# A change to a kernel

A Trainium2 kernel in Tile. Each change is traced through the code before it is run; then its result is given, and at the end why.

## The inputs

From the reference program:

~~~python
D_MODEL = 1024
BATCH = 1
SEQ = 512
DEPTH = 1
CHUNK = 64
MAX_STREAM_CHUNKS = 64
POOL_WINDOWS = (2, 4, 8, 16)
POOL_GROUPS = len(POOL_WINDOWS)
D_POOL = D_MODEL // 2
POOL_GW = D_POOL // POOL_GROUPS
D_CONV = D_MODEL // 2
CONV_WIDTH = 31
N_HEADS = 8
QK_NOPE = 64
QK_ROPE = 32
V_HEAD = 64
Q_LORA = 384
KV_LORA = 256
ROPE_THETA = 10000.0
Q_BLOCK = 128
N_BRANCH = 3
OFF_CONV = D_POOL
OFF_Q = OFF_CONV + 2 * D_CONV
OFF_KV = OFF_Q + Q_LORA
OFF_KR = OFF_KV + KV_LORA
OFF_GATE = OFF_KR + QK_ROPE
D_IN = OFF_GATE + N_BRANCH * D_MODEL
IN_SPLITS = (OFF_CONV, OFF_Q, OFF_KV, OFF_KR, OFF_GATE)
N_EXPERTS = 16
N_GROUPS = 4
EXPERTS_PER_GROUP = N_EXPERTS // N_GROUPS
TOPK_GROUPS = 1
TOP_K = 2
D_EXPERT = 512
MOE_BLOCK = 128
D_PLE = 256
DEEPNORM_ALPHA = (2 * DEPTH) ** 0.25
DEEPNORM_BETA = (8 * DEPTH) ** -0.25
LN_EPS = 1e-5
RMS_EPS = 1e-6
kernel_name = 'hybrid_pool_conv_mla_moe_deepnorm'
~~~

## The kernel

This version passes the check below. Parts that the changes do not touch are left out, as marked.

~~~python
# ... lines 1 to 5 stand in the diff
from concourse import mybir
from concourse._compat import with_exitstack
from concourse.masks import make_identity
F32 = mybir.dt.float32
F32R = mybir.dt.float32r
BF = mybir.dt.bfloat16
I32 = mybir.dt.int32
AF = mybir.ActivationFunctionType
OP = mybir.AluOpType
AX = mybir.AxisListType
PSUM = bass.MemoryType.PSUM
DRAM = bass.MemoryType.DRAM
P = 128
T = 512
D = 1024
KD = D // P
NT = T // P
NH = 8
E = 16
F = 512
CW = 31
ALPHA = 2.0 ** 0.25
LN_EPS = 1e-5
RMS_EPS = 1e-6
OFF_CONV = 512
OFF_Q = 1536
OFF_GATE = 2208
# ... lines 33 to 46 stand in the diff
def trunk_kernel(ctx: ExitStack, tc: tile.TileContext, a, out, dbg=None):
    nc = tc.nc
    dbg = dbg or {}
    def pool(stack, name, side="left", **kw):
        return stack.enter_context(tc.tile_pool(name=name, bufs=1, side=side, reuse_waits="tile", **kw))
    const = pool(ctx, "const")
    small = pool(ctx, "small")
    ring = pool(ctx, "ring")
    psum = pool(ctx, "psum", space=PSUM)
    dram = pool(ctx, "dram", space=DRAM)
    mix, mrg, late, late2 = ExitStack(), ExitStack(), ExitStack(), ExitStack()
    pers = pool(ctx, "pers")
    gen = pool(mix, "gen")
    right = pool(mrg, "right", side="right")
    h_d = dram.tile([T, D], F32, name="h_d")
    h1_d = dram.tile([T, D], F32, name="h1_d")
    mg_d = dram.tile([D, T], F32, name="mg_d")
    th_d = dram.tile([D, T], F32, name="th_d")
    acc_d = dram.tile([T + P, D], F32, name="acc_d")
    def unit(name, shape, dt=F32R):
        return gen.tile([P] + list(shape), dt, name=name, tag="u", bufs=NU)
    def punit(name, shape, dt=F32R):
        return pers.tile([P] + list(shape), dt, name=name, tag="v", bufs=NV)
    def runit(name, shape, dt=F32R):
        return right.tile([P] + list(shape), dt, name=name, tag="r", bufs=NR)
    def wide(name, n=T, dt=F32):
        return gen.tile([P, n], dt, name=name, tag="s", bufs=NS)
    def keep2k(name, n=T, dt=F32):
        return gen.tile([P, n], dt, name=name, tag="zc", bufs=6)
    def tiny(name, n, bufs=3, dt=F32):
        return small.tile([P, n], dt, name=name, bufs=bufs)
    def acc(name):
        return psum.tile([P, 512], F32, name=name, tag="acc", bufs=4)
    def trp(name, dt=F32):
        return psum.tile([P, 512], dt, name=name, tag="tr", bufs=2)
    def rows(v, i0, n):
        return bass.AP(tensor=v.tensor, offset=v.offset + i0 * P, ap=[[P, n], [1, P]])
    def bcast(v, off, n):
        return bass.AP(tensor=v.tensor, offset=v.offset + off, ap=[[0, P], [1, n]])
    def tok(v, tt, n, w):
        return bass.AP(tensor=v.tensor, offset=v.offset + tt * P * w, ap=[[w, P], [1, n]])
    def wsrc(v, off, ld, nk, ncol):
        return bass.AP(tensor=v.tensor, offset=v.offset + off, ap=[[ld, P], [P * ld, nk], [1, ncol]])
    def split(raw, hi, lo, scale=None):
        if scale is None:
            nc.scalar.activation(hi, raw, AF.Copy)
            nc.vector.tensor_tensor(out=lo, in0=raw, in1=hi.bitcast(F32), op=OP.subtract)
        else:
            nc.scalar.activation(hi, raw, AF.Copy, scale=scale)
            nc.vector.scalar_tensor_tensor(out=lo, in0=raw, scalar=scale, in1=hi.bitcast(F32),
                                           op0=OP.mult, op1=OP.subtract)
    def mm3(o, lhs, rhs, first, last):
        nc.tensor.matmul(o, lhs[0], rhs[0], start=first, stop=False)
        nc.tensor.matmul(o, lhs[0], rhs[1], start=False, stop=False)
        nc.tensor.matmul(o, lhs[1], rhs[0], start=False, stop=last)
    ALL = slice(None)
    def pair(hl, *idx):
        return hl[0][idx], hl[1][idx]
    chunks = []
# ... lines 106 to 120 stand in the diff
        nc.sync.dma_start(raw, wsrc(a[name], off, ld, nk, ncol))
        raws.append(raw)
    def emit_chunk():
        i = emitted[0]
        emitted[0] += 1
        key, alloc, gains = chunks[i][0], chunks[i][6], chunks[i][7]
        while len(raws) <= i:
# ... lines 128 to 134 stand in the diff
            for k in range(nk):
                split(raw[:, k, :], hl[0][:, k, :], hl[1][:, k, :], vcol(*gains[k]))
# ... lines 137 to 145 stand in the diff
        return gen.tile([P, D], BF, name="jk", tag="fa", bufs=1)[:, :n]
    def layer_stats(x, n):
        s1 = tiny("s1", 1)
        jk = junk(n)
        nc.scalar.activation(jk, x, AF.Copy, accum_out=s1)
        nm = tiny("nm", 1)
        nc.vector.tensor_scalar(nm, s1, -1.0 / n, None, op0=OP.mult)
        s2 = tiny("s2", 1)
        jk = junk(n)
        nc.scalar.activation(jk, x, AF.Square, bias=nm, accum_out=s2)
        ve = tiny("ve", 1)
        nc.vector.tensor_scalar(ve, s2, 1.0 / n, LN_EPS, op0=OP.mult, op1=OP.add)
        rs = tiny("rs", 1)
        nc.gpsimd.tensor_tensor(out=rs, in0=ve, in1=mhalf[:, :1], op=OP.pow)
        return nm, rs
    def layer_norm(x, g, b, parts=1):
        nm, rs = layer_stats(x, D)
        w = D // parts
        nc.vector.scalar_tensor_tensor(out=x[:, :w], in0=x[:, :w], scalar=nm, in1=g[:, :w], op0=OP.add, op1=OP.mult)
        for i in range(parts):
            c = sl(i, w)
            if i:
                nc.vector.scalar_tensor_tensor(out=x[:, c], in0=x[:, c], scalar=nm, in1=g[:, c],
                                               op0=OP.add, op1=OP.mult)
            nc.vector.scalar_tensor_tensor(out=x[:, c], in0=x[:, c], scalar=rs, in1=b[:, c],
                                           op0=OP.mult, op1=OP.add)
    def load_gb(g, b, alloc):
        r = []
        for n, v in (("lng", g), ("lnb", b)):
            t = alloc(n, [D], F32)
            nc.sync.dma_start(t, bcast(v, 0, D))
            r.append(t)
        return r
# ... lines 179 to 188 left out
    for tt in range(1, NT):
        load_x(tt)
    ident = const.tile([P, P], F32, name="ident")
    make_identity(nc, ident)
    mhalf = const.tile([P, 8], F32, name="mhalf")
# ... lines 194 to 199 left out
    for q in range(4):
        want(("lq", q), "w_in", OFF_Q + 2 * q * P * D_IN, D_IN, 2, 384,
             alloc=lambda nk, nc_: [punit(f"wlq{s}", [nk, nc_]) for s in range(2)])
    for q in range(3):
        want(("lk", q), "w_in", OFF_Q + 384 + 3 * q * P * D_IN, D_IN, min(3, KD - 3 * q), 288,
             alloc=lambda nk, nc_: [runit(f"wlk{s}", [nk, nc_]) for s in range(2)])
# ... lines 206 to 211 left out
    def want_gates(br, proj):
        for m in range(KD):
            want(("gl", br, m), "w_in", OFF_GATE + br * D + P * m, D_IN, KD, P)
            if proj and m % 2 == 0:
                want(("pj", br, m // 2), proj, P * m, D, 4, 256)
    want_qkv(0)
    want(("pw",), "pool_w", 0, P, 4, P)
    want_gates(0, "pool_proj")
    want_qkv(1)
    want_gates(1, None)
# ... lines 222 to 238 stand in the diff
        return hl[0][k // 2][:, k % 2, cols], hl[1][k // 2][:, k % 2, cols]
    def transpose_split(src, tt, hl):
        for q in range(4):
            pp = trp("tp")
            for k in range(2):
                nc.tensor.transpose(pp[:, sl(k)], src[:, sl(2 * q + k)], ident)
            split(pp[:, :256].rearrange("p (k c) -> p k c", k=2), hl[0][q][:, :, sl(tt)], hl[1][q][:, :, sl(tt)])
    hT = new_T("hT", unit)
    for tt in range(NT):
# ... lines 248 to 257 left out
    first = {}
    for key in (("ca", 0), ("cg", 0), ("ca", 1)):
        first[key] = (acc("c0"), take(key))
    for half in range(2):
        for ps, w in first.values():
# ... lines 263 to 268 left out
        nc.sync.dma_start(vr[o:o + n, :], rows(a[name], 0, n))
        vo[name] = o
        o += n
    nvec = o
# ... lines 273 to 288 stand in the diff
    nc.vector.tensor_scalar(dw[:, :, :CW], pd[:, :128].rearrange("p (m c) -> p m c", m=4)[:, :, :CW],
                            0.5, None, op0=OP.mult)
    def vcol(name, i, half=False):
        c = vo[name] + i
        return (vhalf if half else vec)[:, c:c + 1]
    def conv_tile(key):
        if key in first:
            return first[key][0]
        ps = acc("c1")
        w_in_tile(ps, take(key))
        return ps
    for m in range(4):
        pa = conv_tile(("ca", m))
        pg = conv_tile(("cg", m))
        th = wide("th")
        nc.scalar.activation(th, pg, AF.Tanh, scale=0.5)
# ... lines 305 to 321 left out
        for _ in range(n):
            next(tap_it, None)
    def conv_norm():
        nrm = []
        for tt in range(NT):
            pp = trp("cn")
            for m in range(4):
                nc.tensor.transpose(pp[:, sl(m)], cvs[m][:, sl(tt)], ident)
            nm, rs = layer_stats(pp, T)
# ... lines 331 to 335 left out
        hl = [[unit(f"cvh{s}{q}", [2, T]) for q in range(2)] for s in range(2)]
        for m in range(4):
            pp = trp("cb")
            for tt in range(NT):
                nc.tensor.transpose(pp[:, sl(tt)], nrm[tt][:, sl(m)], ident)
            th = wide("th")
            nc.scalar.activation(th, pp, AF.Tanh, scale=vcol("conv_ln_g", m, True), bias=vcol("conv_ln_b", m, True))
            uh = wide("uh")
            nc.scalar.activation(uh, pp, AF.Identity, scale=vcol("conv_ln_g", m, True),
                                 bias=vcol("conv_ln_b", m, True))
# ... lines 346 to 369 stand in the diff
        if lag:
# ... lines 371 to 378 stand in the diff
    nc.vector.tensor_scalar(sin2[:, :, 1, :], cs[:, 1], -1.0, None, op0=OP.mult)
    def rope(o, x, tt, n):
        c = cos2[:, tt:tt + 1]
        s = sin2[:, tt:tt + 1]
# ... lines 383 to 402 stand in the diff
        for k in range(KD):
            mm3(pq[:, :384], kT_of(hT, k, sl(tt)), pair(wlq[k // 2], ALL, k % 2, ALL), k == 0, k == KD - 1)
        for k in range(KD):
            mm3(pk[:, :288], kT_of(hT, k, sl(tt)), pair(wlk[k // 3], ALL, k % 3, ALL), k == 0, k == KD - 1)
        ss = tiny("ss", 2)
# ... lines 408 to 412 left out
        rr = tiny("rr2", 2)
# ... lines 414 to 426 left out
    for tt in range(NT):
# ... lines 428 to 451 left out
        ps = acc("pg")
# ... lines 453 to 455 left out
        ps = acc("pu")
# ... lines 457 to 493 left out
        for tt in range(NT):
# ... lines 495 to 507 left out
        nk = 2 * qp + 2
# ... lines 509 to 514 left out
            ps = psum.tile([P, 512], F32, name="sc", tag="sc", bufs=2)
# ... lines 516 to 535 left out
        po = psum.tile([P, 512], F32, name="po", tag="sc", bufs=2)
# ... lines 537 to 550 left out
        ps = acc("gl")
        w_in_tile(ps, take(("gl", br, m)))
        th = wide("th")
        nc.scalar.activation(th, ps, AF.Tanh, scale=0.5, bias=vcol("b_gate", br * KD + m, True))
        return th
    wp = {}
# ... lines 557 to 559 left out
        py = acc("y")
# ... lines 561 to 572 left out
        th = gate(0, m)
# ... lines 574 to 578 left out
    for m in range(KD):
        th = gate(1, m)
# ... lines 581 to 583 left out
    for m in range(KD):
        th = gate(2, m)
# ... lines 586 to 591 left out
    for m in range(KD):
        th = wide("thc")
        nc.gpsimd.dma_start(th, th_d[sl(m), :])
        project(1, m, lambda s, k: cvh[s][k // 2][:, k % 2, :], th, True)
        hi, lo = kT_of(mT, m, ALL)
        nc.scalar.activation(hi, th, AF.Copy, scale=0.5)
# ... lines 598 to 603 stand in the diff
    def lunit(name, shape, dt=F32R):
        return lateA.tile([P] + list(shape), dt, name=name, bufs=1)
    def wide(name, n=T, dt=F32):
        return moe.tile([P, n], dt, name=name, tag="s", bufs=4)
    def junk(n):
# ... lines 609 to 631 stand in the diff
    nc.gpsimd.memset(tri, 1.0)
    nc.gpsimd.affine_select(out=tri, in_=tri, compare_op=OP.is_gt, fill=0.0, base=0, pattern=[[1, P]],
                            channel_multiplier=-1)
    ones = rt("ones", P, dt=BF)
    nc.gpsimd.memset(ones, 1.0)
    tokid = rt("tokid", NT)
    nc.gpsimd.iota(tokid, pattern=[[P, NT]], base=-T, channel_multiplier=1, allow_small_or_imprecise_dtypes=True)
    slotf = rt("slotf", P)
# ... lines 640 to 655 stand in the diff
            mm3(ps[n, tt], kT_of(mT, 2 * q + k, sl(tt)), pair(w, ALL, k, ALL), q == 0 and k == 0, q == 3 and k == 1)
    def w_out_done(n, tt):
        hr = h1[tt][:, sl(n, 512)]
        nc.vector.scalar_tensor_tensor(out=hr, in0=hr, scalar=ALPHA, in1=ps[n, tt], op0=OP.mult, op1=OP.add)
    for tt in range(NT):
        ps[0, tt] = acc("wo")
    for q in range(4):
# ... lines 663 to 670 stand in the diff
            nc.tensor.transpose(pp[:, sl(tt)], pt[tt // 2][:, tt % 2, sl(k)], ident)
# ... lines 672 to 719 stand in the diff
    s4 = sel.rearrange("p t (g e) -> p (t g) e", e=4)
    pr6 = rt("pr6", NT * 4, 6)
    nc.vector.tensor_tensor(out=pr6[:, :, 0:3], in0=s4[:, :, 0:3], in1=s4[:, :, 1:4], op=OP.add)
    nc.vector.tensor_tensor(out=pr6[:, :, 3:5], in0=s4[:, :, 0:2], in1=s4[:, :, 2:4], op=OP.add)
    nc.vector.tensor_tensor(out=pr6[:, :, 5:6], in0=s4[:, :, 0:1], in1=s4[:, :, 3:4], op=OP.add)
    gs = rt("gs", NT, 4)
    nc.vector.tensor_reduce(out=gs.rearrange("p t g -> p (t g)"), in_=pr6, axis=AX.X, op=OP.max)
    def first_max(v, n, name, o=None):
        mx = rt(name + "m", NT)
        nc.vector.tensor_reduce(out=mx, in_=v, axis=AX.X, op=OP.max)
        if o is None:
            o = rt(name, NT, n)
        nc.vector.tensor_tensor(out=o, in0=v, in1=mx[:, :, None].to_broadcast([P, NT, n]), op=OP.is_equal)
        nc.vector.tensor_tensor(out=o, in0=o, in1=desc[:, None, :n].to_broadcast([P, NT, n]), op=OP.mult)
        nc.vector.tensor_reduce(out=mx, in_=o, axis=AX.X, op=OP.max)
# ... lines 735 to 748 stand in the diff
    first_max(selm, E, "oh0", oh[0])
    selm2 = rt("selm2", NT, E)
    nc.vector.scalar_tensor_tensor(out=selm2, in0=oh[0], scalar=-2e30, in1=selm, op0=OP.mult, op1=OP.add)
    first_max(selm2, E, "oh1", oh[1])
    ohb = rt("ohb", NT, E, dt=BF)
    nc.vector.tensor_tensor(out=ohb, in0=oh[0], in1=oh[1], op=OP.add)
    pps = trp("pos")
    for tt in range(NT):
# ... lines 757 to 762 stand in the diff
        nc.vector.tensor_tensor(out=tmpa, in0=aff, in1=oh[c], op=OP.mult)
        nc.vector.tensor_reduce(out=wts[:, :, c], in_=tmpa, axis=AX.X, op=OP.add)
    wsum = rt("wsum", NT)
    nc.vector.tensor_reduce(out=wsum, in_=wts, axis=AX.X, op=OP.add)
    nc.vector.reciprocal(wsum, wsum)
    nc.vector.tensor_tensor(out=wts, in0=wts, in1=wsum[:, :, None].to_broadcast([P, NT, 2]), op=OP.mult)
    for c in range(2):
        nc.vector.tensor_tensor(out=rv[c][:, :, 0, :], in0=oh[c], in1=tokid[:, :, None].to_broadcast([P, NT, E]),
                                op=OP.mult)
        nc.vector.tensor_tensor(out=rv[c][:, :, 1, :], in0=oh[c], in1=wts[:, :, c:c + 1].to_broadcast([P, NT, E]),
                                op=OP.mult)
    pos = rt("pos", NT, E)
# ... lines 775 to 781 stand in the diff
        nc.vector.tensor_reduce(out=pk_[:, :, c], in_=tmp, axis=AX.X, op=OP.add)
# ... lines 783 to 790 stand in the diff
    sv = rt("sv", 3, E)
    nc.vector.tensor_copy(sv.rearrange("p a e -> p (a e)"), pslot[:, :48])
    sif = rt("sif", E)
    nc.vector.tensor_scalar(sif, sv[:, 2, :], -1.0, 1.0, op0=OP.mult, op1=OP.add)
# ... lines 795 to 800 stand in the diff
    over = rt("over", E)
    nc.vector.tensor_scalar(over, pcn[:, :E], 128.0, None, op0=OP.is_gt)
    for j in (2, 3):
        nc.vector.scalar_tensor_tensor(out=over, in0=pcn[:, :E], scalar=128.0 * j, in1=over, op0=OP.is_gt, op1=OP.add)
    nov = rt("nov", 1)
# ... lines 806 to 820 stand in the diff
            pp = trp("tx")
            for k in range(4):
                nc.tensor.transpose(pp[:, sl(k)], xg[:, sl(4 * q + k)], ident)
            split(pp.rearrange("p (k c) -> p k c", k=4), xe[0][:, sl(q, 4), :], xe[1][:, sl(q, 4), :])
        return xe
    def up_proj(xe, w_up, up, count):
# ... lines 827 to 890 stand in the diff
    def extra_block(i, cum, cume, eid, lane):
        def st(n, *s, dt=F32):
            return moe.tile([P] + list(s), dt, name=n, tag="x" + n, bufs=1)
# ... lines 894 to 906 left out
        pslot = trp("slot")
        for c in range(2):
            for tt in range(NT):
                hit = st("hit", E)
                nc.vector.tensor_tensor(out=hit, in0=oh[c][:, tt, :], in1=es, op=OP.mult)
                rv = st("rvx", 3)
# ... lines 913 to 917 left out
                av = st("av", P)
                nc.vector.tensor_scalar(av, slotf, sp, None, op0=OP.is_equal)
                nc.tensor.matmul(pslot[:, :3], av, rv, start=(c == 0 and tt == 0), stop=(c == 1 and tt == NT - 1))
        sx = st("sx", 3)
# ... lines 922 to 924 left out
        nc.vector.scalar_tensor_tensor(out=sf, in0=sf, scalar=trash, in1=sx[:, 0:1], op0=OP.mult, op1=OP.add)
        si = st("si", 1, dt=I32)
        nc.vector.tensor_scalar(si, sf, float(T), None, op0=OP.add)
        bu = st("bu", 1)
        nc.vector.tensor_scalar(bu, er[:, 0:1], float(D), lane, op0=OP.mult, op1=OP.add)
# ... lines 930 to 939 stand in the diff
            eid = rt("eid", E)
            nc.gpsimd.iota(eid, pattern=[[1, E]], base=0, channel_multiplier=0, allow_small_or_imprecise_dtypes=True)
            lane = rt("lane", 1)
            nc.gpsimd.iota(lane, pattern=[[0, 1]], base=0, channel_multiplier=1, allow_small_or_imprecise_dtypes=True)
            cume = rt("cume", E)
            nc.vector.tensor_copy(cume[:, 0:1], over[:, 0:1])
            for j in range(1, E):
# ... lines 947 to 991 stand in the diff
        nc.scalar.activation(yl[0][:, n, :], dn[n], AF.Copy, scale=wl)
        nc.vector.scalar_tensor_tensor(out=yl[1][:, n, :], in0=dn[n], scalar=wl, in1=yl[0][:, n, :].bitcast(F32),
                                       op0=OP.mult, op1=OP.subtract)
    overflow()
    def final_psum(tt, n):
# ... lines 997 to 1000 left out
        return psum.tile([P, 512], F32, name="fin", tag="sc", bufs=2)
    def final_sum(tt):
        po = [final_psum(tt, n) for n in range(2)]
        s1 = tiny("s1h", 2)
        for n in range(2):
# ... lines 1006 to 1017 stand in the diff
        s2 = tiny("s2h", 2)
        for n in range(2):
            nc.scalar.activation(junk(T), po[n], AF.Square, bias=nm, accum_out=s2[:, n:n + 1])
# ... lines 1021 to 1027 stand in the diff
        ve = tiny("ve", 1)
        nc.vector.tensor_scalar(ve, s2[:, 0:1], s2[:, 1:2], 1.0 / D, op0=OP.add, op1=OP.mult)
        nc.vector.tensor_scalar(ve, ve, LN_EPS, None, op0=OP.add)
        rs = tiny("rs", 1)
        nc.gpsimd.tensor_tensor(out=rs, in0=ve, in1=mhalf[:, :1], op=OP.pow)
# ... lines 1033 to 1039 stand in the diff
    fst = [final_sum(0), final_sum(1)]
    frs = [final_scale(0)]
    for tt in range(1, NT):
        if tt + 1 < NT:
            fst.append(final_sum(tt + 1))
# ... lines 1045 to 1066 left out
~~~

## The check

Each version is built for the chip and then run in the instruction-level simulator with its race detector on. The run must end, and the outputs must be finite and agree with the reference within bounds. A version can fail by a data race, a semaphore race, a deadlock, NaN or inf, wrong values, a read of memory that it has not written, or a refusal by the build. The simulator fills memory that was never written with NaN and refuses most reads of bytes that still belong to an earlier tile. Tile gives a tile its slot at its first write; tiles of one tag take their slots in the order in which the code first writes them, while other ready work may be reordered; a deadlock over slots is found when the kernel is built.

## Change 1, to the kernel above

~~~diff
--- before.py
+++ after.py
@@ -1,5 +1,6 @@
 import itertools
 import math
+from collections import deque
 from contextlib import ExitStack
 import concourse.bass as bass
 import concourse.tile as tile
@@ -33,14 +34,17 @@
 D_IN = 5280
 SCALE = 96 ** -0.5
 NEG = -1e30
-PLO = (0, 256, 512, 768, 1024)
-NU = 12
-NV = 11
+NU = 13
+NV = 10
+NR2 = 0
+NR3 = 4
+NP2 = 3
+NP3 = 2
+LA = 3
+UA = 3
 NR = 8
 NS = 6
-NX = 3
 PLE_AT = (1, 3)
-NR3 = 1
 def sl(i, n=P):
     return slice(i * n, (i + 1) * n)
 @with_exitstack
@@ -106,15 +110,12 @@
     ready = {}
     def want(key, name, off, ld, nk, ncol, alloc=None, gains=None):
         chunks.append((key, name, off, ld, nk, ncol, alloc, gains))
-    def ring_hl(nk, ncol):
-        return [ring.tile([P, nk, ncol], F32R, name=n, tag=n, bufs=3) for n in ("whi", "wlo")]
     raws = []
-    raw_limit = [0]
     emitted = [0]
     def raw_tile(key, shape):
-        if key[0] in ("wo", "pg", "pp"):
-            return punit("raw", shape, F32)
         return gen.tile([P] + shape, F32, name="raw", tag="raw", bufs=3)
+    def next_hl(nk, ncol):
+        return [ring.tile([P, nk, ncol], F32R, name=n, tag=n, bufs=3) for n in ("whi", "wlo")]
     def emit_raw():
         key, name, off, ld, nk, ncol = chunks[len(raws)][:6]
         raw = raw_tile(key, [nk, ncol])
@@ -128,7 +129,7 @@
             emit_raw()
         raw = raws[i]
         nk, ncol = raw.shape[1:]
-        hl = (alloc or ring_hl)(nk, ncol)
+        hl = (alloc or next_hl)(nk, ncol)
         if gains is None:
             split(raw, hl[0], hl[1])
         else:
@@ -137,9 +138,9 @@
         ready[key] = hl
     def take(key, ahead=2):
         i = next(i for i, c in enumerate(chunks) if c[0] == key)
-        while emitted[0] < min(i + 1 + ahead, len(chunks)):
+        while emitted[0] < min(i + 1 + ahead, half_chunks):
             emit_chunk()
-        while len(raws) < min(i + 4, raw_limit[0]):
+        while len(raws) < min(i + 4, half_chunks):
             emit_raw()
         return ready.pop(key)
     def junk(n):
@@ -222,17 +223,30 @@
     want_gates(2, "mla_proj")
     for m in range(0, KD, 2):
         want(("pj", 1, m // 2), "conv_proj", P * m, D, 4, 256)
+    half_chunks = len(chunks)
     for n in range(2):
         for q in range(4):
-            want(("wo", n, q), "w_out", 2 * q * P * D + 512 * n, D, 2, 512,
-                 alloc=(lambda nk, nc_: [res.tile([P, nk, nc_], F32R, name=f"wres{s}", bufs=1) for s in range(2)])
-                 if (n, q) == (1, 3) else None)
-    for q in range(4):
-        if q == 2:
-            raw_limit[0] = len(chunks)
+            want(("wo", n, q), "w_out", 2 * q * P * D + 512 * n, D, 2, 512)
+    def want_ple(q):
         for j in range(2):
-            want(("pg", q, j), "ple_gate", PLO[q] + 4 * j * P * D, D, 4, PLO[q + 1] - PLO[q])
-        want(("pp", q), "ple_proj", PLO[q], D, 2, PLO[q + 1] - PLO[q])
+            want(("pg", q, j), "ple_gate", 256 * q + 4 * j * P * D, D, 4, 256)
+        want(("pp", q), "ple_proj", 256 * q, D, 2, 256)
+    def want_expert(part, e, n):
+        nk = 4 if part == "xu" else 2
+        for q in range(nk):
+            want((part, e, n, q), {"xu": "exp_w_up", "xd": "exp_w_down"}[part],
+                 e * 2 * nk * P * D + 2 * q * P * D + 512 * n, D, 2, 512)
+    want_ple(0)
+    want_ple(1)
+    want_expert("xu", 0, 0)
+    for e in range(E):
+        want_expert("xu", e, 1)
+        if e + 1 < E:
+            want_expert("xu", e + 1, 0)
+        for n in range(2):
+            want_expert("xd", e, n)
+        if e in PLE_AT:
+            want_ple(2 + PLE_AT.index(e))
     def new_T(name, alloc):
         return [[alloc(f"{name}{s}{q}", [2, T]) for q in range(KD // 2)] for s in range(2)]
     def kT_of(hl, k, cols):
@@ -273,16 +287,16 @@
     dwr = gen.tile([32, 512], F32, name="dwr", tag="s", bufs=NS)
     nc.sync.dma_start(dwr[:CW, :], bass.AP(tensor=a["conv_dw"].tensor, offset=a["conv_dw"].offset,
                                               ap=[[512, CW], [1, 512]]))
-    pos_i = small.tile([P, NT], I32, name="pos_i", bufs=1)
+    pos_i = gen.tile([P, NT], I32, name="pos_i", bufs=1)
     nc.sync.dma_start(pos_i, bass.AP(tensor=a["positions"].tensor, offset=a["positions"].offset,
                                        ap=[[1, P], [P, NT]]))
-    vec = const.tile([P, nvec], F32, name="vec")
+    vec = gen.tile([P, nvec], F32, name="vec", bufs=1)
     pv = trp("pv")
     nc.tensor.transpose(pv[:, :nvec], vr[:nvec, :], ident[:nvec, :nvec])
     nc.vector.tensor_copy(vec, pv[:, :nvec])
-    vhalf = const.tile([P, nvec], F32, name="vhalf")
+    vhalf = gen.tile([P, nvec], F32, name="vhalf", bufs=1)
     nc.vector.tensor_scalar(vhalf, vec, 0.5, None, op0=OP.mult)
-    dw = const.tile([P, 4, 32], F32, name="dw")
+    dw = gen.tile([P, 4, 32], F32, name="dw", bufs=1)
     pd = trp("pd")
     for m in range(4):
         nc.tensor.transpose(pd[:, m * 32:m * 32 + CW], dwr[:CW, sl(m)], ident[:CW, :CW])
@@ -346,24 +360,30 @@
             nc.vector.scalar_tensor_tensor(out=uh, in0=th, scalar=1.0, in1=uh, op0=OP.add, op1=OP.mult)
             split(uh, hl[0][m // 2][:, m % 2, :], hl[1][m // 2][:, m % 2, :])
         return hl
-    posf = const.tile([P, NT], F32, name="posf")
+    def zero_acc(zr):
+        nc.gpsimd.memset(zr, 0.0)
+        for i in range(NT + 1):
+            nc.gpsimd.dma_start(acc_d[sl(i), :].rearrange("p (n c) -> p n c", n=2),
+                                zr[:, None, :].to_broadcast([P, 2, 512]))
+    zero_acc(wide("zr"))
+    posf = gen.tile([P, NT], F32, name="posf", bufs=1)
     nc.vector.tensor_copy(posf, pos_i)
-    invf = const.tile([P, 16], F32, name="invf")
+    invf = gen.tile([P, 16], F32, name="invf", bufs=1)
     for j in range(16):
         nc.gpsimd.memset(invf[:, j:j + 1], float(10000.0 ** (-j / 16.0)))
-    ang = const.tile([P, NT, 16], F32, name="ang")
+    ang = gen.tile([P, NT, 16], F32, name="ang", bufs=1)
     for tt in range(NT):
         nc.vector.tensor_scalar(ang[:, tt, :], invf, posf[:, tt:tt + 1], None, op0=OP.mult)
-    cs = const.tile([P, 2, NT, 16], F32, name="cs")
+    cs = gen.tile([P, 2, NT, 16], F32, name="cs", bufs=1)
     c1 = 6.28125
     c2 = 0.0019350051879882812
     c3 = 2.0 * math.pi - c1 - c2
     magic = 12582912.0
     for s, (turn, lag) in enumerate(((0.25, 0.5 * math.pi), (0.0, 0.0))):
-        kk = small.tile([P, NT, 16], F32, name="kk", bufs=2)
+        kk = gen.tile([P, NT, 16], F32, name="kk", bufs=2)
         nc.vector.tensor_scalar(kk, ang, 1.0 / (2.0 * math.pi), turn, op0=OP.mult, op1=OP.add)
         nc.vector.tensor_scalar(kk, kk, magic, magic, op0=OP.add, op1=OP.subtract)
-        rr = small.tile([P, NT, 16], F32, name="rr", bufs=2)
+        rr = gen.tile([P, NT, 16], F32, name="rr", bufs=2)
         nc.vector.scalar_tensor_tensor(out=rr, in0=kk, scalar=-c1, in1=ang, op0=OP.mult, op1=OP.add)
         nc.vector.scalar_tensor_tensor(out=rr, in0=kk, scalar=-c2, in1=rr, op0=OP.mult, op1=OP.add)
         nc.vector.scalar_tensor_tensor(out=rr, in0=kk, scalar=-c3, in1=rr, op0=OP.mult, op1=OP.add)
@@ -371,8 +391,8 @@
             nc.vector.tensor_scalar(rr, rr, lag, None, op0=OP.add)
         nc.vector.tensor_scalar(rr, rr, 3.1415925, -3.1415925, op0=OP.min, op1=OP.max)
         nc.scalar.activation(cs[:, s], rr, AF.Sin)
-    cos2 = const.tile([P, NT, 2, 16], F32, name="cos2")
-    sin2 = const.tile([P, NT, 2, 16], F32, name="sin2")
+    cos2 = gen.tile([P, NT, 2, 16], F32, name="cos2", bufs=1)
+    sin2 = gen.tile([P, NT, 2, 16], F32, name="sin2", bufs=1)
     for j in range(2):
         nc.vector.tensor_copy(cos2[:, :, j, :], cs[:, 0])
     nc.vector.tensor_copy(sin2[:, :, 0, :], cs[:, 1])
@@ -383,20 +403,20 @@
         if n > 1:
             c = c.to_broadcast([P, n, 2, 16])
             s = s.to_broadcast([P, n, 2, 16])
-        ta = small.tile([P, n, 2, 16], F32, name="ropea", tag=f"ropea{n}", bufs=2)
-        tb = small.tile([P, n, 2, 16], F32, name="ropeb", tag=f"ropeb{n}", bufs=2)
+        ta = gen.tile([P, n, 2, 16], F32, name="ropea", tag=f"ropea{n}", bufs=2)
+        tb = gen.tile([P, n, 2, 16], F32, name="ropeb", tag=f"ropeb{n}", bufs=2)
         nc.vector.tensor_tensor(out=ta, in0=x, in1=c, op=OP.mult)
         nc.vector.tensor_tensor(out=tb, in0=x, in1=s, op=OP.mult)
         nc.vector.tensor_tensor(out=o[:, :, 0, :], in0=ta[:, :, 0, :], in1=tb[:, :, 1, :], op=OP.add)
         nc.vector.tensor_tensor(out=o[:, :, 1, :], in0=ta[:, :, 1, :], in1=tb[:, :, 0, :], op=OP.add)
-    rcnt = const.tile([P, 16], F32, name="rcnt")
+    rcnt = gen.tile([P, 16], F32, name="rcnt", bufs=1)
     nc.gpsimd.iota(rcnt, pattern=[[1, 16]], base=1, channel_multiplier=0,
                    allow_small_or_imprecise_dtypes=True)
     nc.vector.reciprocal(rcnt, rcnt)
     wlq = [take(("lq", q)) for q in range(4)]
     wlk = [take(("lk", q)) for q in range(3)]
-    cT = [(unit if k < 4 else punit)(f"cT{k}", [2, T]) for k in range(5)]
-    krot = const.tile([P, NT, 1, 2, 16], F32, name="krot")
+    cT = [unit(f"cT{k}", [2, T]) for k in range(5)]
+    krot = gen.tile([P, NT, 1, 2, 16], F32, name="krot", bufs=1)
     def latents(tt):
         pq = acc("pq")
         pk = acc("pk")
@@ -598,6 +618,9 @@
         nc.vector.scalar_tensor_tensor(out=lo, in0=th, scalar=0.5, in1=hi.bitcast(F32),
                                        op0=OP.mult, op1=OP.subtract)
     mix.close()
+    manual = ExitStack()
+    manual.enter_context(tc.manual_schedule())
+    resid = pool(ctx, "resid")
     moe = pool(ctx, "moe")
     lateA = pool(late, "lateA")
     res = pool(late2, "res")
@@ -609,23 +632,49 @@
         return moe.tile([P, D], BF, name="jk", tag="s", bufs=4)[:, :n]
     def rt(n, *s, dt=F32):
         return moe.tile([P] + list(s), dt, name=n, bufs=1)
-    zr = wide("zr")
-    nc.gpsimd.memset(zr, 0.0)
-    for n in range(2):
-        nc.gpsimd.dma_start(acc_d[T:T + P, sl(n, 512)], zr)
-    gb1 = load_gb(a["ln1_g"], a["ln1_b"], lambda n, s_, dt: res.tile([P] + s_, dt, name=n, bufs=1))
-    h1T = new_T("h1T", lunit)
+    raw_slots = deque([(pers, "v", NV)] * NV + [(moe, "mr2", NR2)] * NR2)
+    hl_slots = deque([(ring, ("whi", "wlo"), 3)] * 3 + [(res, ("rhi", "rlo"), NP2)] * NP2)
+    def raw_tile(key, shape):
+        pl, tag, n = raw_slots[0]
+        raw_slots.rotate(-1)
+        return pl.tile([P] + shape, F32, name="raw", tag=tag, bufs=n)
+    def next_hl(nk, ncol):
+        pl, tags, n = hl_slots[0]
+        hl_slots.rotate(-1)
+        return [pl.tile([P, nk, ncol], F32R, name=t, tag=t, bufs=n) for t in tags]
+    def prefetch():
+        while len(raws) < min(emitted[0] + len(raw_slots), len(chunks)):
+            emit_raw()
+    def take(key, ahead=None):
+        i = next(i for i, c in enumerate(chunks) if c[0] == key)
+        while emitted[0] < min(i + 1 + (LA if ahead is None else ahead), len(chunks)):
+            emit_chunk()
+            prefetch()
+        return ready.pop(key)
+    def gather(si, xg):
+        nc.gpsimd.indirect_dma_start(out=xg, out_offset=None, in_=h1_d[:, :],
+                                     in_offset=bass.IndirectOffsetOnAxis(ap=si, axis=0),
+                                     bounds_check=T - 1, oob_is_err=False)
+        return xg
+    first_raws = emitted[0] + 8
+    while len(raws) < first_raws:
+        emit_raw()
     h1 = []
     for tt in range(NT):
-        h1.append(res.tile([P, D], F32, name=f"h1{tt}", bufs=1))
+        h1.append(resid.tile([P, D], F32, name=f"h1{tt}", bufs=1))
         nc.gpsimd.dma_start(h1[tt], h_d[sl(tt), :])
-    pT = [lunit(f"pT{s}", [2, T]) for s in range(2)]
+    gb1 = load_gb(a["ln1_g"], a["ln1_b"], lambda n, s_, dt: res.tile([P] + s_, dt, name=n, bufs=1))
+    rw = rt("rw", KD, E)
+    nc.sync.dma_start(rw, wsrc(a["w_router"], 0, E, KD, E))
     pt = [wide(f"pt{j}").rearrange("p (t c) -> p t c", t=2) for j in range(2)]
     for j in range(2):
         nc.sync.dma_start(pt[j], bass.AP(tensor=a["p"].tensor, offset=a["p"].offset + j * 2 * P * 256,
                                          ap=[[256, P], [P * 256, 2], [1, 256]]))
     rbias = rt("rbias", E)
     nc.sync.dma_start(rbias, bcast(a["router_bias"], 0, E))
+    prefetch()
+    h1T = [lunit(f"h1T{s_}", [KD, T]) for s_ in range(2)]
+    pT = [lunit(f"pT{s_}", [2, T]) for s_ in range(2)]
     desc = rt("desc", E)
     nc.gpsimd.iota(desc, pattern=[[-1, E]], base=E, channel_multiplier=0, allow_small_or_imprecise_dtypes=True)
     tri = rt("tri", P, dt=BF)
@@ -640,16 +689,6 @@
     nc.gpsimd.iota(slotf, pattern=[[1, P]], base=0, channel_multiplier=0, allow_small_or_imprecise_dtypes=True)
     trash = rt("trash", 1)
     nc.gpsimd.iota(trash, pattern=[[0, 1]], base=0, channel_multiplier=1, allow_small_or_imprecise_dtypes=True)
-    rw = rt("rw", KD, E)
-    nc.sync.dma_start(rw, wsrc(a["w_router"], 0, E, KD, E))
-    rwh, rwl = rt("rwh", KD, E, dt=F32R), rt("rwl", KD, E, dt=F32R)
-    split(rw, rwh, rwl)
-    aff = rt("aff", NT, E)
-    def logits(tt):
-        lg = psum.tile([P, 512], F32, name="lg", tag="sc", bufs=2)[:, :E]
-        for k in range(KD):
-            mm3(lg, kT_of(h1T, k, sl(tt)), (rwh[:, k, :], rwl[:, k, :]), k == 0, k == KD - 1)
-        nc.scalar.activation(aff[:, tt, :], lg, AF.Tanh, scale=0.5)
     ps = {}
     def w_out_tiles(n, q, tt, w):
         for k in range(2):
@@ -663,8 +702,8 @@
         w = take(("wo", 0, q))
         for tt in range(NT):
             w_out_tiles(0, q, tt, w)
-    for tt in range(NT):
-        w_out_done(0, tt)
+    rwh, rwl = rt("rwh", KD, E, dt=F32R), rt("rwl", KD, E, dt=F32R)
+    split(rw, rwh, rwl)
     for k in range(2):
         pp = trp("pp")
         for tt in range(NT):
@@ -672,48 +711,93 @@
         nc.scalar.activation(pT[0][:, k, :], pp, AF.Copy, scale=0.5)
         nc.vector.scalar_tensor_tensor(out=pT[1][:, k, :], in0=pp, scalar=0.5, in1=pT[0][:, k, :].bitcast(F32),
                                        op0=OP.mult, op1=OP.subtract)
+    for tt in range(NT):
+        w_out_done(0, tt)
     w2 = [take(("wo", 1, q), 3 - q) for q in range(4)]
-    def norm1(tt):
-        ps[1, tt] = acc("wo")
-        for q in range(4):
-            w_out_tiles(1, q, tt, w2[q])
+    plg = psum.tile([P, 512], F32, name="lg", tag="sc", bufs=2)[:, :NT * E]
+    aff = rt("aff", NT, E)
+    stats = {}
+    def norm_sums(tt):
         w_out_done(1, tt)
-        layer_norm(h1[tt], *gb1)
+        s1 = tiny("s1", 1)
+        nc.scalar.activation(junk(D), h1[tt], AF.Copy, accum_out=s1)
+        nm = tiny("nm", 1)
+        nc.vector.tensor_scalar(nm, s1, -1.0 / D, None, op0=OP.mult)
+        s2 = tiny("s2", 1)
+        nc.scalar.activation(junk(D), h1[tt], AF.Square, bias=nm, accum_out=s2)
+        nc.vector.scalar_tensor_tensor(out=h1[tt], in0=h1[tt], scalar=nm, in1=gb1[0], op0=OP.add, op1=OP.mult)
+        ve = tiny("ve", 1)
+        nc.vector.tensor_scalar(ve, s2, 1.0 / D, LN_EPS, op0=OP.mult, op1=OP.add)
+        rs = tiny("rs", 1)
+        nc.gpsimd.tensor_tensor(out=rs, in0=ve, in1=mhalf[:, :1], op=OP.pow)
+        nc.vector.scalar_tensor_tensor(out=h1[tt], in0=h1[tt], scalar=rs, in1=gb1[1], op0=OP.mult, op1=OP.add)
         nc.gpsimd.dma_start(h1_d[sl(tt), :], h1[tt])
         dump("h1", tt, h1[tt])
-    norm1(0)
-    for tt in range(1, NT):
-        norm1(tt)
-        transpose_split(h1[tt - 1], tt - 1, h1T)
-        logits(tt - 1)
-    transpose_split(h1[3], 3, h1T)
+    def h1_T(tt):
+        for q in range(2):
+            pp = trp("tp")
+            for k in range(4):
+                nc.tensor.transpose(pp[:, sl(k)], h1[tt][:, sl(4 * q + k)], ident)
+            split(pp.rearrange("p (k c) -> p k c", k=4), h1T[0][:, sl(q, 4), sl(tt)], h1T[1][:, sl(q, 4), sl(tt)])
+    def logits(tt):
+        for k in range(KD):
+            mm3(plg[:, sl(tt, E)], (h1T[0][:, k, sl(tt)], h1T[1][:, k, sl(tt)]), (rwh[:, k, :], rwl[:, k, :]),
+                k == 0, k == KD - 1)
+    pw_ = {}
+    def ple_weights(q):
+        for j in range(2):
+            pw_[q, j] = take(("pg", q, j), 1 - j)
+        pw_[q, 2] = take(("pp", q), 0)
+    def ple_mm(q, tt):
+        pg = acc("plg")[:, :256]
+        for k in range(KD):
+            mm3(pg, (h1T[0][:, k, sl(tt)], h1T[1][:, k, sl(tt)]), pair(pw_[q, k // 4], ALL, k % 4, ALL),
+                k == 0, k == KD - 1)
+        pe = acc("pe")[:, :256]
+        for k in range(2):
+            mm3(pe, (pT[0][:, k, sl(tt)], pT[1][:, k, sl(tt)]), pair(pw_[q, 2], ALL, k, ALL), k == 0, k == 1)
+        th = wide("th", 256)
+        nc.scalar.activation(th, pg, AF.Tanh, scale=0.5)
+        return q, tt, th, pe
+    def ple_add(q, tt, th, pe):
+        nc.vector.scalar_tensor_tensor(out=th, in0=th, scalar=1.0, in1=pe, op0=OP.add, op1=OP.mult)
+        hr = h1[tt][:, sl(q, 256)]
+        nc.vector.scalar_tensor_tensor(out=hr, in0=hr, scalar=ALPHA, in1=th, op0=OP.mult, op1=OP.add)
+    def w_out_row(tt, qs):
+        for q in qs:
+            if q == 0:
+                ps[1, tt] = acc("wo")
+            w_out_tiles(1, q, tt, w2[q])
+    w_out_row(0, range(4))
+    norm_sums(0)
+    w_out_row(1, range(4))
+    norm_sums(1)
+    w_out_row(2, range(2))
+    h1_T(0)
+    w_out_row(2, range(2, 4))
+    norm_sums(2)
+    logits(0)
+    w_out_row(3, range(2))
+    h1_T(1)
+    w_out_row(3, range(2, 4))
+    norm_sums(3)
     mrg.close()
+    logits(1)
+    ple_weights(0)
+    e0 = ple_mm(0, 0)
+    h1_T(2)
+    ple_add(*e0)
+    e0 = ple_mm(0, 1)
+    h1_T(3)
+    logits(2)
+    ple_add(*e0)
+    e0 = ple_mm(0, 2)
+    ple_weights(1)
     logits(3)
-    ples = []
-    def ple_store():
-        for tt, q, th in ples:
-            nc.gpsimd.dma_start(acc_d[sl(tt), PLO[q]:PLO[q + 1]], th, accum_op=OP.add)
-        ples.clear()
-    def ple(q):
-        n = PLO[q + 1] - PLO[q]
-        w = [take(("pg", q, j), 0) for j in range(2)]
-        wp = take(("pp", q), 0)
-        for tt in range(NT):
-            ps = acc("plg")[:, :n]
-            for k in range(KD):
-                mm3(ps, kT_of(h1T, k, sl(tt)), pair(w[k // 4], ALL, k % 4, ALL), k == 0, k == KD - 1)
-            th = wide("th", n)
-            nc.scalar.activation(th, ps, AF.Tanh, scale=0.5)
-            pe = psum.tile([P, 512], F32, name="pe", tag="sc", bufs=2)[:, :n]
-            for k in range(2):
-                mm3(pe, (pT[0][:, k, sl(tt)], pT[1][:, k, sl(tt)]), pair(wp, ALL, k, ALL), k == 0, k == 1)
-            nc.vector.scalar_tensor_tensor(out=th, in0=th, scalar=1.0, in1=pe, op0=OP.add, op1=OP.mult)
-            ples.append((tt, q, th))
-    for tt in range(NT):
-        nc.scalar.activation(h1[tt], h1[tt], AF.Copy, scale=ALPHA)
-        nc.gpsimd.dma_start(acc_d[sl(tt), :], h1[tt])
-    late2.close()
-    moer = pool(ctx, "moer", side="right")
+    nc.scalar.activation(aff.rearrange("p t e -> p (t e)"), plg, AF.Tanh, scale=0.5)
+    ple_add(*e0)
+    e3 = ple_mm(0, 3)
+    f0 = ple_mm(1, 0)
     nc.vector.tensor_scalar(aff, aff, 1.0, 0.5, op0=OP.add, op1=OP.mult)
     sel = rt("sel", NT, E)
     nc.vector.tensor_tensor(out=sel, in0=aff, in1=rbias[:, None, :].to_broadcast([P, NT, E]), op=OP.add)
@@ -735,14 +819,14 @@
         nc.vector.tensor_tensor(out=o, in0=desc[:, None, :n].to_broadcast([P, NT, n]),
                                 in1=mx[:, :, None].to_broadcast([P, NT, n]), op=OP.is_equal)
         return o
-    keep = first_max(gs, 4, "keep")
+    kept = first_max(gs, 4, "keep")
     selm = rt("selm", NT, E)
     sm4 = selm.rearrange("p t (g e) -> p (t g) e", e=4)
     def per_expert(v):
         return v.rearrange("p t g -> p (t g)")[:, :, None].to_broadcast([P, NT * 4, 4])
-    nc.vector.tensor_tensor(out=sm4, in0=s4, in1=per_expert(keep), op=OP.mult)
+    nc.vector.tensor_tensor(out=sm4, in0=s4, in1=per_expert(kept), op=OP.mult)
     off = rt("off", NT, 4)
-    nc.vector.tensor_scalar(off, keep, 1.0, 1e30, op0=OP.subtract, op1=OP.mult)
+    nc.vector.tensor_scalar(off, kept, 1.0, 1e30, op0=OP.subtract, op1=OP.mult)
     nc.vector.tensor_tensor(out=sm4, in0=sm4, in1=per_expert(off), op=OP.add)
     rv = [rt(f"rv{c}", NT, 3, E) for c in range(2)]
     oh = [rv[c][:, :, 2, :] for c in range(2)]
@@ -757,6 +841,7 @@
         o = pps[:, sl(tt, E)]
         for t2 in range(tt + 1):
             nc.tensor.matmul(o, tri if t2 == tt else ones, ohb[:, t2, :], start=t2 == 0, stop=t2 == tt)
+    f1 = ple_mm(1, 1)
     wts = rt("wts", NT, 2)
     tmpa = rt("tmpa", NT, E)
     for c in range(2):
@@ -775,7 +860,6 @@
     nc.vector.tensor_copy(pos.rearrange("p t e -> p (t e)"), pps[:, :NT * E])
     pk_ = rt("pk", NT, 2)
     tmp = rt("tmpw", NT, E)
-    pslot = trp("slot")
     avs = []
     for c in range(2):
         nc.vector.tensor_tensor(out=tmp, in0=pos, in1=oh[c], op=OP.mult)
@@ -783,8 +867,14 @@
         av = wide("av").rearrange("p (t s) -> p t s", t=NT)
         nc.vector.tensor_tensor(out=av, in0=slotf[:, None, :].to_broadcast([P, NT, P]),
                                 in1=pk_[:, :, c:c + 1].to_broadcast([P, NT, P]), op=OP.is_equal)
+        avs.append(av)
+    ple_add(*e3)
+    ple_add(*f0)
+    f2 = ple_mm(1, 2)
+    pslot = trp("slot")
+    for c in range(2):
         for tt in range(NT):
-            nc.tensor.matmul(pslot[:, :48], av[:, tt, :], rv[c][:, tt].rearrange("p a e -> p (a e)"),
+            nc.tensor.matmul(pslot[:, :48], avs[c][:, tt, :], rv[c][:, tt].rearrange("p a e -> p (a e)"),
                              start=(c == 0 and tt == 0), stop=(c == 1 and tt == NT - 1))
     gidx = rt("gidx", E, dt=I32)
     nc.vector.tensor_scalar(gidx, pslot[:, :E], float(T), None, op0=OP.add)
@@ -795,6 +885,11 @@
     nc.vector.scalar_tensor_tensor(out=sif, in0=sif, scalar=trash, in1=sv[:, 0, :], op0=OP.mult, op1=OP.add)
     sidx = rt("sidx", E, dt=I32)
     nc.vector.tensor_scalar(sidx, sif, float(T), None, op0=OP.add)
+    xg = moe.tile([P, D], F32, name="xg", bufs=1)
+    nc.gpsimd.memset(xg, 0.0)
+    gather(gidx[:, 0:1], xg)
+    ple_add(*f1)
+    f3 = ple_mm(1, 3)
     pcn = trp("cnt")
     for tt in range(NT):
         nc.tensor.matmul(pcn[:, :E], ones, ohb[:, tt, :], start=tt == 0, stop=tt == NT - 1)
@@ -806,15 +901,8 @@
     nc.vector.tensor_reduce(out=nov, in_=over, axis=AX.X, op=OP.add)
     novi = rt("novi", 1, dt=I32)
     nc.vector.tensor_copy(novi, nov)
-    xgs = [moer.tile([P, D], F32, name=f"xg{i}", bufs=1) for i in range(2)]
-    for x in xgs:
-        nc.gpsimd.memset(x, 0.0)
-    xg_next = itertools.cycle(xgs)
-    def gather(si, xg):
-        nc.gpsimd.indirect_dma_start(out=xg, out_offset=None, in_=h1_d[:, :],
-                                     in_offset=bass.IndirectOffsetOnAxis(ap=si, axis=0),
-                                     bounds_check=T - 1, oob_is_err=False)
-        return xg
+    ple_add(*f2)
+    ple_add(*f3)
     def flip(xg):
         xe = [moer.tile([P, KD, P], F32R, name=f"xe{s}", bufs=2) for s in range(2)]
         for q in range(2):
@@ -827,64 +915,43 @@
         for _ in range(count):
             k, n, w = next(w_up)
             mm3(up[n], pair(xe, ALL, k, ALL), w, k == 0, k == KD - 1)
-    def up_start(e, xe):
-        up = [acc("up") for _ in range(2)]
-        w_up = stream(a["exp_w_up"], e * D * D, KD)
-        up_proj(xe, w_up, up, KD)
-        return up, w_up, xe
     def glu(up):
         s = wide("s")
         nc.scalar.activation(s, up[0], AF.Silu)
         nc.vector.tensor_tensor(out=s, in0=s, in1=up[1], op=OP.mult)
         return s
-    def down_proj(s, w_dn):
+    def act_T(s):
         pp = trp("ta")
         for k in range(4):
             nc.tensor.transpose(pp[:, sl(k)], s[:, sl(k)], ident)
         ae = [moer.tile([P, 4, P], F32R, name=f"ae{s_}", bufs=1) for s_ in range(2)]
         split(pp.rearrange("p (k c) -> p k c", k=4), ae[0], ae[1])
+        return ae
+    def down_proj(ae, w_dn):
         dn = [psum.tile([P, 512], F32, name="dn", tag="sc", bufs=2) for _ in range(2)]
         for k, n, w in w_dn:
             mm3(dn[n], pair(ae, ALL, k, ALL), w, k == 0, k == 3)
         return dn
     def scatter(dn, wt, si):
-        yb = moer.tile([P, D], F32, name="yb", bufs=2)
+        yb = moer.tile([P, D], F32, name="yb", bufs=1)
         for n in range(2):
             nc.scalar.activation(yb[:, sl(n, 512)], dn[n], AF.Copy, scale=wt)
         nc.gpsimd.indirect_dma_start(out=acc_d[:, :], out_offset=bass.IndirectOffsetOnAxis(ap=si, axis=0),
                                      in_=yb, in_offset=None, compute_op=OP.add)
-    counth = [0]
-    raw_slots = [(pers, "v", NV), (moe, "mr2", 2), (moer, "mr3", 1)]
-    raw_turn = []
-    def mraw_tile(shape):
-        if not raw_turn:
-            raw_turn.extend(r for r in raw_slots for _ in range(r[2]))
-        pl, tag, n = raw_turn.pop(0)
-        return pl.tile([P] + shape, F32, name="mraw", tag=tag, bufs=n)
-    def moe_hl():
-        i = counth[0] % (3 + NX)
-        counth[0] += 1
-        if i < 3:
-            return ring_hl(2, 512)
-        return [moer.tile([P, 2, 512], F32R, name=n, bufs=NX) for n in ("xhi", "xlo")]
-    def stream(v, off, nk):
-        for n in range(2):
-            for q in range(nk // 2):
-                raw = mraw_tile([2, 512])
-                nc.sync.dma_start(raw, wsrc(v, off + 2 * q * P * D + 512 * n, D, 2, 512))
-                hl = moe_hl()
-                split(raw, hl[0], hl[1])
-                for k in range(2):
-                    yield 2 * q + k, n, pair(hl, ALL, k, ALL)
+    def stream(key, n, first, last, ahead=None):
+        for q in range(first, last):
+            w = take(key + (n, q), ahead)
+            for k in range(2):
+                yield 2 * q + k, n, pair(w, ALL, k, ALL)
     def row_stream(v, base, nk):
         for k in range(nk):
-            raw = mraw_tile([2, 512])
+            raw = raw_tile(None, [2, 512])
             ix = small.tile([P, 1], I32, name="ix", bufs=4)
             nc.vector.tensor_scalar(ix, base, float(k * P), None, op0=OP.add)
             nc.gpsimd.indirect_dma_start(out=raw.rearrange("p n c -> p (n c)"), out_offset=None,
                                          in_=v.rearrange("l e k n -> (l e k) n"),
                                          in_offset=bass.IndirectOffsetOnAxis(ap=ix, axis=0))
-            hl = moe_hl()
+            hl = next_hl(2, 512)
             split(raw, hl[0], hl[1])
             for n in range(2):
                 yield k, n, pair(hl, ALL, n, ALL)
@@ -930,10 +997,10 @@
         bd = st("bd", 1)
         nc.vector.tensor_scalar(bd, er[:, 0:1], float(F), lane, op0=OP.mult, op1=OP.add)
         up = [acc("up") for _ in range(2)]
-        xg = mraw_tile([D])
+        xg = raw_tile(None, [D])
         nc.gpsimd.memset(xg, 0.0)
         up_proj(flip(gather(si, xg)), row_stream(a["exp_w_up"], bu, KD), up, 2 * KD)
-        scatter(down_proj(glu(up), row_stream(a["exp_w_down"], bd, 4)), sx[:, 1:2], si)
+        scatter(down_proj(act_T(glu(up)), row_stream(a["exp_w_down"], bd, 4)), sx[:, 1:2], si)
     def overflow():
         n_extra = nc.values_load(novi[0:1, 0:1], min_val=0, max_val=7)
         with tc.If(n_extra > 0):
@@ -947,45 +1014,59 @@
                 nc.vector.tensor_tensor(out=cume[:, j:j + 1], in0=cume[:, j - 1:j], in1=over[:, j:j + 1], op=OP.add)
             cum = rt("cum", E)
             nc.vector.tensor_tensor(out=cum, in0=cume, in1=over, op=OP.subtract)
+            zero_acc(wide("zr"))
             for i in range(7):
                 extra_block(i, cum, cume, eid, lane)
             final_loads()
     def final_loads():
         for tt in range(NT):
-            nc.sync.dma_start(fin[tt], acc_d[sl(tt), :])
-    xg = [gather(gidx[:, e:e + 1], next(xg_next)) for e in range(2)]
-    ple(0)
-    ple(1)
-    ple_store()
-    cur = up_start(0, flip(xg[0]))
+            nc.gpsimd.dma_start(h1[tt], acc_d[sl(tt), :], accum_op=OP.add)
+    late2.close()
+    for i in range(NP2):
+        hl_slots.remove((res, ("rhi", "rlo"), NP2))
+    moer = pool(ctx, "moer", side="right")
+    hl_slots.extendleft([(moer, ("xhi", "xlo"), NP3)] * NP3)
+    raw_slots.extendleft([(moer, "mr3", NR3)] * NR3)
+    def up_part(e, n, first, last):
+        if (n, first) == (0, 0):
+            ups[e] = [acc("up") for _ in range(2)]
+        up_proj(xes[e], stream(("xu", e), n, first, last), ups[e], 2 * (last - first))
+    ups, xes = {}, {}
+    xes[0] = flip(xg)
+    gather(gidx[:, 1:2], xg)
+    up_part(0, 0, 0, 4)
     for e in range(E):
-        up, w_up, xe = cur
+        more = e + 1 < E
+        if more:
+            xes[e + 1] = flip(xg)
         if e + 2 < E:
-            xg.append(gather(gidx[:, e + 2:e + 3], next(xg_next)))
-        if e + 1 < E:
-            xe2 = flip(xg[e + 1])
-        up_proj(xe, w_up, up, KD)
-        s = glu(up)
-        if e + 1 < E:
-            cur = up_start(e + 1, xe2)
-        dn = down_proj(s, stream(a["exp_w_down"], e * F * D, 4))
-        if e + 1 < E:
+            gather(gidx[:, e + 2:e + 3], xg)
+        up_part(e, 1, 0, 4)
+        s = glu(ups[e])
+        if more:
+            up_part(e + 1, 0, 0, UA)
+        ae = act_T(s)
+        if more:
+            up_part(e + 1, 0, UA, 4)
+        dn = down_proj(ae, itertools.chain(stream(("xd", e), 0, 0, 2), stream(("xd", e), 1, 0, 2)))
+        if more:
             scatter(dn, sv[:, 1, e:e + 1], sidx[:, e:e + 1])
         if e in PLE_AT:
-            ple(2 + PLE_AT.index(e))
-            ple_store()
+            q = 2 + PLE_AT.index(e)
+            ple_weights(q)
+            for tt in range(NT):
+                ple_add(*ple_mm(q, tt))
         if e == PLE_AT[1]:
             late.close()
             lateB = pool(ctx, "lateB")
-            raw_slots.append((lateB, "mr4", NR3))
             toks = wide("toks")
             nc.gpsimd.iota(toks, pattern=[[1, T]], base=-T, channel_multiplier=0,
                            allow_small_or_imprecise_dtypes=True)
             last_hit = lateB.tile([P, T], F32R, name="last_hit", bufs=1)
             nc.vector.tensor_scalar(last_hit, toks, sv[:, 0, E - 1:E], None, op0=OP.is_equal)
             gb2 = load_gb(a["ln2_g"], a["ln2_b"], lambda n, s_, dt: lateB.tile([P] + s_, dt, name=n, bufs=1))
+    manual.close()
     wl = sv[:, 1, E - 1:E]
-    fin = [lateB.tile([P, D], F32, name=f"fin{tt}", bufs=1) for tt in range(NT)]
     final_loads()
     yl = [lateB.tile([P, 2, 512], F32R, name=f"yl{s_}", bufs=1) for s_ in range(2)]
     for n in range(2):
@@ -1006,12 +1087,12 @@
             for s_ in range(2):
                 nc.tensor.matmul(po[n], last_hit[:, sl(tt)], yl[s_][:, n, :], start=s_ == 0, stop=tt == 0 and s_ == 1)
             if tt == 0:
-                hr = fin[tt][:, sl(n, 512)]
+                hr = h1[tt][:, sl(n, 512)]
                 nc.vector.scalar_tensor_tensor(out=hr, in0=po[n], scalar=1.0, in1=hr, op0=OP.mult, op1=OP.add,
                                                accum_out=s1[:, n:n + 1])
                 po[n] = hr
             else:
-                nc.tensor.matmul(po[n], ident, fin[tt][:, sl(n, 512)], start=False, stop=True)
+                nc.tensor.matmul(po[n], ident, h1[tt][:, sl(n, 512)], start=False, stop=True)
                 nc.scalar.activation(junk(T), po[n], AF.Copy, accum_out=s1[:, n:n + 1])
         nm = tiny("nm", 1)
         nc.vector.tensor_scalar(nm, s1[:, 0:1], s1[:, 1:2], -1.0 / D, op0=OP.add, op1=OP.mult)
@@ -1021,7 +1102,7 @@
         return po, nm, s2
     def final_scale(tt):
         po, nm, s2 = fst[tt]
-        r = fin[tt]
+        r = h1[tt]
         for n in range(2):
             nc.vector.scalar_tensor_tensor(out=r[:, sl(n, 512)], in0=po[n], scalar=nm, in1=gb2[0][:, sl(n, 512)],
                                            op0=OP.add, op1=OP.mult)
@@ -1033,7 +1114,7 @@
         return rs
     def final_store(tt, rs):
         for n in range(2):
-            hr = fin[tt][:, sl(n, 512)]
+            hr = h1[tt][:, sl(n, 512)]
             nc.vector.scalar_tensor_tensor(out=hr, in0=hr, scalar=rs, in1=gb2[1][:, sl(n, 512)],
                                            op0=OP.mult, op1=OP.add)
             nc.sync.dma_start(out[sl(tt), sl(n, 512)], hr)
~~~

### Trace

1. The hunks, in order.
- Imports and constants: `deque` is added. `NU` goes from 12 to 13 and `NV` from 11 to 10. `NR2=0, NR3=4, NP2=3, NP3=2, LA=3, UA=3` are set.
- Chunk helpers: `ring_hl` becomes `next_hl`, and `take` is bounded by `half_chunks`.
- Chunk list: PLE stays in 256-column quarters, and the expert weights become chunks.
- Constants: `vec`, `dw`, `cos2`, `krot` and others move from `const`/`small` to `gen`; `cT[4]` moves to `unit`.
- `zero_acc` clears all of `acc_d`.
- After `mix.close()`: `tc.manual_schedule()` is entered, `resid` holds `h1`, and `raw_slots`/`hl_slots` are deques.
- Norm 1, logits and PLE are interleaved by hand. All logits share one bank, `plg`. PLE uses two `acc` banks per call and one `s` tile.
- Routing: both `av` tiles are kept in `avs`, and the slot matmuls move to a later point.
- Experts: one `xg`, one `yb`, `act_T`, `stream` over `take`, and `late2.close()` later.
- Final: `fin` is replaced by `h1`, with an accumulating load.

2. Early hunks. `vcol` reads `vec` and `vhalf`, which are now in `gen`. Is either read after `mix.close()`? The printed later code does not call `vcol`: chunks after `half_chunks` carry no `gains`, so `emit_chunk` takes `split(raw, hl[0], hl[1])`. `pos_i`, `rcnt` and `krot` belong to attention and pooling, which end before the close. This closes on the printed lines.

3. `acc_d`. `zero_acc` writes `sl(i)` for i = 0..4, which is rows 0 to 639 = T + P. Each write moves [P, 2, 512] from a broadcast source, so every destination element is named once. Scatters add to it through tracked DRAM tiles. `final_loads` then adds `acc_d` into `h1[tt]`, which already holds ALPHA·h1 plus the PLE terms from `ple_add`. An accumulate must be issued from GpSimd, as the Trainium skill's DMA page states, and both of these use `nc.gpsimd`. In the overflow branch `zero_acc` is called again before the extra blocks, after the first `final_loads`: `overflow()` stands after `final_loads()`, so the first sum is already in `h1` and re-zeroing avoids counting it twice. Closed.

4. `plg`. The four groups write columns `sl(tt, E)` of one bank, each with `k == 0` as start. Can a later start destroy an earlier group? The Trainium skill's PSUM page says a start clears the bits, not the data, and each group finishes all 8 k before the next begins. `logits(0)` through `logits(3)` are issued one after another on TensorE. The data stays until `nc.scalar.activation(aff..., plg, ...)`. `plg` holds one of the two `sc` banks, and no other `sc` tile is taken until `dn`. Closed.

5. Weight slots after the pool change. `hl_slots` has 3 ring pairs and `NP2` = 3 res pairs, so 6 in all. Chunks are numbered 0 to 7 for `wo`, then 8, 9, 10 for PLE quarter 0 and 11, 12, 13 for quarter 1. `ple_weights(1)` is written before `e3 = ple_mm(0, 3)`, so 8 to 13 are live together. That is six in six slots: indices mod 6 are 2, 3, 4, 5, 0, 1, all distinct. It fits exactly. The last `take(("pp", q), 0)` has no look-ahead, so nothing beyond chunk 13 is emitted when `late2.close()` removes the res pairs. Closed.

6. Raw slots. `prefetch` keeps `len(raws)` at no more than `emitted[0] + len(raw_slots)`, which is 10 with `NR2` = 0. Each emitted chunk's split is the last reader of its raw, and `emit_chunk` precedes `prefetch`. The `extendleft` of 4 `mr3` slots puts the next four raws there, then the ten `v` again. The counts match.

7. PSUM `acc`, 4 banks, around the split PLE calls. `e3` leaves `pe(0,3)` live and `f0` leaves `pe(1,0)`. `f1 = ple_mm(1, 1)` needs `pg` and `pe`. With the free-pool rule this is 2 + 2 = 4, and `pg` of `e3` and `f0` ended at their Tanh. It fits exactly. `f2` comes after `ple_add(*e3)` and `ple_add(*f0)`: `pe(1,1)` + 2 = 3. Closed for banks.

8. The `s` tag. `wide` is `moe.tile(..., tag="s", bufs=4)`, and `junk` shares it. `pt` ends with the `pT` transposes, and `junk` ends inside `norm_sums(3)`. Tiles first written from `e3 = ple_mm(0, 3)` up to the second `av`, with their last readers:
- `th` of `e3`: written by the Tanh in `ple_mm(0, 3)`, last read in `ple_add(*e3)`.
- `th` of `f0`: last read in `ple_add(*f0)`.
- `th` of `f1`: written by `f1 = ple_mm(1, 1)`, before `wts`, last read in `ple_add(*f1)`, after the gather.
- `av` for c = 0: written on VectorE, last read by the `pslot` matmuls.
- `av` for c = 1: likewise.

`ple_add(*e3)` stands after the whole `for c in range(2)` loop. At the c = 1 trip, four tiles are live: `th` e3, `th` f0, `th` f1 and `av` 0. The fifth, `av` 1, needs a slot.

9. Who can free one before `av` 1 is written? The candidates are as follows.
- `th` e3 and `th` f0 are freed by `nc.vector.scalar_tensor_tensor` in `ple_add`, the same engine as the `av` 1 write and behind it in the code.
- `th` f1 is freed by a still later VectorE instruction.
- `av` 0 is freed by the `pslot` matmuls with c = 0. On TensorE these stand behind `f2`. The Tanh of `f2` needs an `s` slot that comes after `av` 1 in the tag's order, though the `pg` matmuls of `f2` do not wait on that Tanh. `pe` of `f2` is a fifth claim on `acc`: `pe` e3, f0 and f1 and `pg` f2 are live until `ple_add(*e3)`, which is behind `av` 1. So TensorE stops at `pe` of `f2`, before `pslot`.

Every release waits on an instruction behind the waiting write, on VectorE or through it.

10. Can reordering save it? In ordinary Tile scheduling `ple_add(*e3)` is ready work and could go ahead of `av` 1. The diff enters `manual.enter_context(tc.manual_schedule())` before this code and closes it only after the expert loop. The hand interleaving of `w_out_row(2, range(2))`, `h1_T(0)` and similar pieces points to the written order being kept. What that context does is not printed here, so this is the remaining uncertainty. With written order per engine, the cycle is certain and independent of data.

11. Remaining places. `xg` is reused by `gather` after `flip` has read it, and Tile orders that. `up_part` holds 2 `acc` banks for e and 2 for e+1: `glu(ups[e])` comes before the start of e+1, so there is room. PLE inside the loop has `ups[e+1]` live (2 banks) plus `pg` and `pe`, which is 4 and fits. `itertools.chain` matches the chunk order `xd` n = 0 then n = 1. No other fault appears.

12. Weighing. Data order, banks and weight slots hold. The `s` tag is asked for five live tiles with four slots, and the release sits behind the blocked write on VectorE. The forecast is a slot deadlock found at build, with a pass only if the scheduler may move `ple_add(*e3)` ahead of the second `av`.

13. Correction to the constants in step 5: the diff reads `NP2 = 3`, and the six-in-six count uses it, so that step stands.

Verdict before the run: it deadlocks (chance of passing: 22 in 100).

### Result

The version deadlocked.

~~~text
DeadlockException: Deadlock detected!
Tile av_5201 (needed by I-5202, InstTensorTensor from kernel.py::868) is waiting for a slot of tag 's' of pool 'moe' (bufs=4); all of that tag's slots are held by av_5197, th_5057, th_5091, th_5175.
Tile pe_5232 (needed by I-5233, InstMatmult from kernel.py::103) is waiting for a slot of tag 'acc' of pool 'psum' (bufs=4); all of that tag's slots are held by pe_5050, pe_5084, pe_5168, plg_5207.
If the tiles on a line above must be live at the same time, raise bufs= for their tag or give some of them another tag.
  line 1144, in kernel: with tile.TileContext(nc) as tc:
~~~

## Trying a fix

Steps 8 and 9 found it: av_5201 waits on th_5057, th_5091, th_5175 and av_5197, and pe_5232 on the three `pe` tiles and plg_5207. One early `ple_add(*e3)` frees a slot of each tag without raising bufs.

~~~diff
--- before.py
+++ after.py
@@ -861,4 +861,5 @@
     pk_ = rt("pk", NT, 2)
     tmp = rt("tmpw", NT, E)
+    ple_add(*e3)
     avs = []
     for c in range(2):
@@ -869,5 +870,4 @@
                                 in1=pk_[:, :, c:c + 1].to_broadcast([P, NT, P]), op=OP.is_equal)
         avs.append(av)
-    ple_add(*e3)
     ple_add(*f0)
     f2 = ple_mm(1, 2)
~~~

With `e3` added before the loop, `s` holds `th` of `f0` and `f1` and both `av` tiles, four in four. `acc` holds `pe` of `f0` and `f1` plus the two banks of `f2`, also four. The moved add waits only on TensorE and ScalarE work written before it, so no new cycle forms, and no memory is added. A later deadlock, hidden until now by this one, remains the risk, but the expert loop's counts appear to fit. Chance of passing: 80 in 100.

The patched version passed the check.

The pass confirms that the earlier `ple_add(*e3)` cures the fault for the check and that no hidden fault stops it; the version was not run on a chip. Given up is `e3`'s deferral behind both `av` builds; moving `ple_add(*f0)` instead looks possible. "waits only on TensorE and ScalarE work" is false: the add writes `h1[3]`, so it also waits for the earlier `h1_d` store DMA.

## Why change 1 failed

The rule is Tile's: a tile takes its slot at its first write, and that write waits while all `bufs` slots of its tag are held. Before the change no `ple` call stood among the routing lines, and each `av` was read by the `pslot` matmuls inside its own trip of the loop, so its release was written before the next `av`.

On a chip. The build stops while the instructions are being ordered, so no program exists and nothing reaches a chip.

The trace in hindsight. Step 11 overcounts: when PLE runs inside the expert loop, only `up_part(e + 1, 0, ...)` has been written for the next expert, and it writes `ups[e + 1][0]` alone. By the first-write rule that is one `acc` bank and not two, so with `pg` and `pe` the count is three of four; the conclusion that it fits stands.

Steps 8 and 9 decided it, and they hold; step 9 had also set down the `acc` wait.

Step 10 rested on a guess that `tc.manual_schedule()` keeps the written order. Both runs agree with it: the add did not go ahead of the second `av` until its line was moved there. What the context does in detail is not printed. The failing build stopped too early to test the data doubts closed in steps 2 to 4 and the slot doubts closed in step 11; the patched version, which differs only in where one add stands, passed the check with them in place.

To carry over. When `tc.manual_schedule()` is combined with hand-interleaved calls that keep a tile live across other takers of its tag, count the tag's live tiles at each first write. Where they already fill all `bufs` slots, check that at least one of them can be released without the waiting write and without anything queued behind it; a release that stands before it in the written order is the simple case.
